# A change to a kernel

A Trainium2 kernel in Tile for eight cores. Each change is traced through the code before it is run; then its result is given, and at the end why.

## The inputs

From the reference program:

~~~python
D_MODEL = 1024
BATCH = 1
SEQ = 2048
DEPTH = 1
CONV_WIDTH = D_MODEL
CONV_K = 3
N_Q_HEADS = 16
N_KV_HEADS = 4
HEAD_DIM = 64
ATTN_WIDTH = N_Q_HEADS * HEAD_DIM
KV_WIDTH = N_KV_HEADS * HEAD_DIM
WINDOW = 128
BLOCK = 128
N_BRANCHES = 2
EPS = 1e-6
NEG_INF = -1e30
IN_SIZES = (CONV_WIDTH, CONV_WIDTH, CONV_WIDTH, CONV_WIDTH,
            ATTN_WIDTH, KV_WIDTH, KV_WIDTH, ATTN_WIDTH,
            N_BRANCHES * D_MODEL)
IN_COLS = sum(IN_SIZES)
SPLIT_POINTS = tuple(int(c) for c in np.cumsum(IN_SIZES)[:-1])
kernel_name = "hybrid_shortconv_swa_sink_gated_block"
_drawn_inputs = setup_float32
def setup_float32(seed: int = 0) -> dict:
    key = jax.random.key(0)
    ks = jax.random.split(key, 12)
    f32 = jnp.float32
    x = jax.random.normal(ks[0], (BATCH, SEQ, D_MODEL), f32)
    norm_g = 1.0 + 0.05 * jax.random.normal(ks[1], (DEPTH, D_MODEL), f32)
    w_in = jax.random.normal(ks[2], (DEPTH, D_MODEL, IN_COLS), f32) * D_MODEL ** -0.5
    conv_w = jax.random.normal(ks[3], (DEPTH, CONV_K, CONV_WIDTH), f32) * CONV_K ** -0.5
    q_norm_g = 1.0 + 0.05 * jax.random.normal(ks[4], (DEPTH, HEAD_DIM), f32)
    k_norm_g = 1.0 + 0.05 * jax.random.normal(ks[5], (DEPTH, HEAD_DIM), f32)
    sinks = 0.5 * jax.random.normal(ks[6], (DEPTH, N_Q_HEADS), f32)
    w_conv_out = jax.random.normal(ks[7], (DEPTH, CONV_WIDTH, D_MODEL), f32) * CONV_WIDTH ** -0.5
    w_attn_out = jax.random.normal(ks[8], (DEPTH, ATTN_WIDTH, D_MODEL), f32) * ATTN_WIDTH ** -0.5
    gate_b = 0.02 * jax.random.normal(ks[9], (DEPTH, N_BRANCHES * D_MODEL), f32)
    w_out = jax.random.normal(ks[10], (DEPTH, D_MODEL, D_MODEL), f32) * D_MODEL ** -0.5
    return {"x": x, "norm_g": norm_g, "w_in": w_in, "conv_w": conv_w,
            "q_norm_g": q_norm_g, "k_norm_g": k_norm_g, "sinks": sinks,
            "w_conv_out": w_conv_out, "w_attn_out": w_attn_out,
            "gate_b": gate_b, "w_out": w_out}
def setup_float32(seed=0):
    import zlib
    import numpy as np
    out = dict(_drawn_inputs(seed))
    spreads = {}
    factors = {'q_norm_g': 8.0, 'k_norm_g': 8.0, 'sinks': 200.0, 'gate_b': 8.0}
    for name, (base, spread) in spreads.items():
        noise = np.random.default_rng([zlib.crc32(name.encode()), seed]).standard_normal(out[name].shape)
        drawn = base * np.exp(spread * noise) if base else spread * noise
        out[name] = __import__('jax').numpy.asarray(drawn.astype(out[name].dtype))
    for name, factor in factors.items():
        out[name] = (out[name] * factor).astype(out[name].dtype)
    return out
def setup_inputs():
    return {k: jnp.asarray(v).astype(jnp.bfloat16) for k, v in setup_float32(0).items()}
~~~

## The kernel

This version passes the check below.

~~~python
import numpy as np
import concourse.bass as bass
import concourse.tile as tile
from concourse import mybir
from concourse.libnrt import (
    PhysicalAddress,
    get_dma_mask_from_physical,
    logical_to_physical_core_id,
)
F32 = mybir.dt.float32
BF16 = mybir.dt.bfloat16
U8 = mybir.dt.int8
ACT = mybir.ActivationFunctionType
ALU = mybir.AluOpType
AX = mybir.AxisListType
ENG = mybir.EngineType
NCORE = 8
D = 1024
S = 2048
R = S // NCORE
KT = D // 128
EPS = 1e-6
WARM = 4
def input_shard_spec():
    return {"x": (None, ("core_a", "core_b", "hbm"), None)}
def kernel(tc, ins, outs):
    nc = tc.nc
    out = outs[0]
    x = ins["x"][0]
    w_in = ins["w_in"][0]
    wco, wao, wo = ins["w_conv_out"][0], ins["w_attn_out"][0], ins["w_out"][0]
    tab = np.zeros((NCORE * 128, 2), np.float32)
    tab[:, 0] = 1.0
    tab[:128, 0] = 0.0
    tab[:128, 1] = -1e30
    tabt = nc.inline_tensor(tab, name="flagtab")
    from contextlib import ExitStack
    with ExitStack() as es:
        const = es.enter_context(tc.tile_pool(name="const", bufs=1))
        wpool = es.enter_context(tc.tile_pool(name="w", bufs=14))
        act = es.enter_context(tc.tile_pool(name="act", bufs=1))
        tmp = es.enter_context(tc.tile_pool(name="tmp", bufs=2))
        att = es.enter_context(tc.tile_pool(name="att", bufs=2))
        pmm = es.enter_context(tc.tile_pool(name="pmm", bufs=3, space=bass.MemoryType.PSUM))
        ps_ = es.enter_context(tc.tile_pool(name="ps", bufs=1, space=bass.MemoryType.PSUM))
        es.enter_context(tc.manual_schedule())
        def load_w(src, c0, name, eng=None, parts=1):
            t = wpool.tile([128, KT, 256], BF16, name=name, tag="w")
            n = KT // parts
            for i in range(parts):
                (eng or nc.sync).dma_start(out=t[:, i * n:(i + 1) * n, :],
                                           in_=src[i * n * 128:(i + 1) * n * 128, c0:c0 + 256].rearrange("(t p) c -> p t c", p=128))
            return t
        warm = const.tile([128, 512], BF16, name="warm")
        nc.vector.memset(warm[:], 0.0)
        small = const.tile([8, 128], BF16, name="small")
        nc.gpsimd.dma_start(out=small[0:8, :], in_=ins["norm_g"][0].rearrange("(t p) -> t p", p=128))
        wps = pmm.tile([128, 512], F32, name="wps", tag="mm")
        for _ in range(WARM):
            nc.tensor.matmul(wps[:], warm[:, 0:128], warm[:], start=True, stop=True)
        nc.tensor.matmul(wps[:, 0:192], warm[:, 0:128], warm[:, 0:192], start=True, stop=True)
        xn = [act.tile([128, D], BF16, name=f"x{b}") for b in range(2)]
        for i in range(2):
            nc.sync.dma_start(out=xn[0][:, i * 512:(i + 1) * 512], in_=x[0:128, i * 512:(i + 1) * 512])
        nc.sync.dma_start(out=xn[1][:], in_=x[128:256, :])
        wK = wpool.tile([128, KT, 256], BF16, name="wK", tag="w")
        def half_wk(eng, i):
            eng.dma_start(out=wK[:, i * 4:i * 4 + 4, :], in_=w_in[i * 512:(i + 1) * 512, 5120:5376].rearrange("(t p) c -> p t c", p=128))
        half_wk(nc.sync, 0)
        nc.scalar.preload_act_table(ACT.Exp)
        half_wk(nc.sync, 1)
        wV = load_w(w_in, 5376, "wV", parts=2)
        wq = {t0: load_w(w_in, 4096 + t0 * 128, f"wq{t0}", parts=2 if t0 == 0 else 1) for t0 in (0, 2, 4, 6)}
        xh = act.tile([128, 2, 256], BF16, name="xh")
        xq = act.tile([64, D], BF16, name="xq")
        pid = nc.sync.partition_id()
        flag = const.tile([128, 2], F32, name="flag")
        nc.sync.dma_start(out=flag[:], in_=tabt[bass.ds(pid * 128, 128), :])
        ident = const.tile([128, 128], BF16, name="ident")
        onesb = const.tile([128, 128], BF16, name="onesb")
        nc.gpsimd.memset(onesb[:], 1.0)
        nc.gpsimd.affine_select(ident[:], onesb[:], [[1, 128]], ALU.is_equal, 0.0, base=0, channel_multiplier=-1)
        mhalf = const.tile([128, 16], F32, name="mhalf")
        nc.vector.memset(mhalf[:], -0.5)
        bones = const.tile([128, 2], BF16, name="bones")
        nc.vector.memset(bones[:], 0.0)
        nc.vector.memset(bones[0:64, 0:1], 1.0)
        nc.vector.memset(bones[64:128, 1:2], 1.0)
        smallB = const.tile([42, 128], BF16, name="smallB")
        for i, nm_ in enumerate(("q_norm_g", "k_norm_g")):
            for c in range(2):
                nc.gpsimd.dma_start(out=smallB[40 + i:41 + i, c * 64:(c + 1) * 64], in_=ins[nm_][:, :])
        nc.gpsimd.dma_start(out=smallB[0:24, :], in_=ins["conv_w"][0].rearrange("k (t p) -> (k t) p", p=128))
        nc.gpsimd.dma_start(out=smallB[24:40, :], in_=ins["gate_b"][0].rearrange("(t p) -> t p", p=128))
        sink = const.tile([128, 16], BF16, name="sink")
        nc.gpsimd.dma_start(out=sink[:], in_=ins["sinks"][:, :].to_broadcast([128, 16]))
        mask = const.tile([128, 128], U8, name="mask")
        kvt = [act.tile([128, 784], BF16, name=f"kvt{b}") for b in range(3)]
        halo = tc.collective(replica_groups=[list(range(NCORE))], shared_outs=[kvt[0][:]], sems=1, stream="halo")
        hc = halo.__enter__()
        xr = act.tile([128, KT, 256], BF16, name="xr")
        xT = act.tile([128, KT, 258], BF16, name="xT")
        ss = const.tile([128, 2], F32, name="ss")
        ssh = const.tile([128, 2], F32, name="ssh")
        rm = const.tile([128, 2], F32, name="rm")
        rr = const.tile([128, 2], F32, name="rr")
        em = const.tile([128, 2, 2], F32, name="em")
        junk = tmp.tile([128, D], BF16, name="junk", tag="th")
        smallT = const.tile([128, 8], F32, name="smallT")
        ng = smallT
        nb = 5
        xt = {}
        def x_trans(b):
            pt = pmm.tile([128, KT, 128], BF16, name="pt", tag="mm")
            ptb = ps_.tile([128, 3, 128], BF16, name="ptb", tag=f"S{b}")
            for kt in range(KT):
                if b == 0 and kt == 4:
                    load_ng()
                nc.tensor.transpose(pt[:, kt, :] if kt < nb else ptb[:, kt - nb, :], xn[b][:, kt * 128:(kt + 1) * 128], ident[:])
            xt[b] = pt, ptb
        def load_ng():
            psm = ps_.tile([128, 8], BF16, name="psm", tag="PT")
            nc.tensor.transpose(psm[:], small[:], ident[0:8, 0:8])
            nc.vector.tensor_copy(smallT[:], psm[:])
        def x_evac(b):
            pt, ptb = xt[b]
            c = slice(b * 128, (b + 1) * 128)
            for k0, k1 in ((0, 2), (2, nb)):
                nc.vector.tensor_tensor(xr[:, k0:k1, c], pt[:, k0:k1, :], ng[:, k0:k1].unsqueeze(2).to_broadcast([128, k1 - k0, 128]), ALU.mult)
            for kt in range(nb, KT):
                nc.scalar.activation(xr[:, kt, c], ptb[:, kt - nb, :], ACT.Copy, scale=ng[:, kt:kt + 1])
        def x_rms(b):
            if b == 0:
                nc.vector.tensor_tensor(ss[:, 0:1], ssh[:, 0:1], ssh[:, 1:2], ALU.add)
            nc.vector.tensor_scalar(rm[:, b:b + 1], ss[:, b:b + 1], 1.0 / D, EPS, ALU.mult, ALU.add)
            nc.gpsimd.tensor_tensor(rr[:, b:b + 1], rm[:, b:b + 1], mhalf[:, 0:1], ALU.pow)
        def x_square(b):
            if b == 0:
                for i in range(2):
                    nc.scalar.activation(junk[:, i * 512:(i + 1) * 512], xn[0][:, i * 512:(i + 1) * 512], ACT.Square, accum_out=ssh[:, i:i + 1])
            else:
                nc.scalar.activation(junk[:], xn[b][:], ACT.Square, accum_out=ss[:, b:b + 1])
        def warm_pe(n, c):
            for _ in range(n):
                nc.tensor.matmul(wps[:, 0:c], warm[:, 0:128], warm[:, 0:c], start=True, stop=True)
        dg = [tmp.tile([128, 2, 128], BF16, name="dg", tag="dg") for b in range(2)]
        rhi = const.tile([128, 2], BF16, name="rhi")
        rsp = const.tile([128, 2, 2], F32, name="rsp")
        def x_split(b):
            i = slice(b, b + 1)
            nc.gpsimd.tensor_copy(rhi[:, i], rr[:, i])
            nc.gpsimd.tensor_copy(rsp[:, 0, i], rhi[:, i])
            nc.gpsimd.tensor_tensor(rsp[:, 1, i], rr[:, i], rsp[:, 0, i], ALU.subtract)
        def x_diag(b):
            for j in range(2):
                nc.vector.tensor_scalar(dg[b][:, j, :], ident[:], rsp[:, j, b:b + 1], None, ALU.mult)
        def x_scale(b):
            rbc = ps_.tile([128, 128], F32, name="rbc", tag="PT")
            for j in range(2):
                nc.tensor.matmul(rbc[:], onesb[:], dg[b][:, j, :], start=j == 0, stop=j == 1)
            nc.vector.tensor_tensor(xT[:, :, 2 + b * 128:130 + b * 128], xr[:, :, b * 128:(b + 1) * 128],
                                    rbc[:].unsqueeze(1).to_broadcast([128, KT, 128]), ALU.mult)
            if b == 1:
                nc.vector.tensor_copy(kvt[2][:, 768:784].rearrange("p (t c) -> p t c", c=2), xT[:, :, 256:258])
        k12 = pmm.tile([128, 2, 256], F32, name="k12", tag="mm")
        v12 = pmm.tile([128, 2, 256], F32, name="v12", tag="mm")
        def kv_mm(ps, w, b):
            for kt in range(KT):
                nc.tensor.matmul(ps[:, b, :], xr[:, kt, b * 128:(b + 1) * 128], w[:, kt, :], start=kt == 0, stop=kt == KT - 1)
        x_square(0)
        x_trans(0)
        x_evac(0)
        x_trans(1)
        x_evac(1)
        x_rms(0)
        x_square(1)
        kv_mm(k12, wK, 0)
        x_split(0)
        x_rms(1)
        x_split(1)
        nc.vector.tensor_scalar(em[:, 0], rm[:], EPS, None, ALU.mult)
        nc.vector.tensor_scalar(em[:, 1], rm[:], 64 * EPS, None, ALU.mult)
        nc.gpsimd.affine_select(mask[:], onesb[:], [[-1, 128]], ALU.is_ge, 0.0, base=0, channel_multiplier=1)
        kv_mm(k12, wK, 1)
        kraw = tmp.tile([128, 8, 64], F32, name="kraw", tag="kraw", bufs=1)
        ksq = tmp.tile([128, 8, 64], F32, name="ksq", tag="ksq", bufs=1)
        ks = const.tile([128, 2, 4], F32, name="ks")
        kn = tmp.tile([128, 8, 64], BF16, name="kn", tag="kn", bufs=1)
        k8 = k12[:].rearrange("p b (h d) -> p (b h) d", h=4)
        nc.scalar.activation(ksq[:], k8, ACT.Square)
        nc.vector.tensor_copy(kraw[:], k8)
        nc.vector.tensor_reduce(ks[:].rearrange("p b h -> p (b h)"), ksq[:], AX.X, ALU.add)
        for b in range(2):
            nc.vector.tensor_scalar(ks[:, b, :], ks[:, b, :], 1.0 / 64, em[:, 0, b:b + 1], ALU.mult, ALU.add)
        nc.gpsimd.tensor_tensor(ks[:], ks[:], mhalf[:, 0:8].rearrange("p (b h) -> p b h", b=2), ALU.pow)
        for b in range(2):
            x_diag(b)
        rk = ks[:].rearrange("p b h -> p (b h)").unsqueeze(2).to_broadcast([128, 8, 64])
        kv_mm(v12, wV, 0)
        kv_mm(v12, wV, 1)
        for b in range(2):
            nc.scalar.activation(kvt[b + 1][:, 512:768], v12[:, b, :], ACT.Copy, scale=rr[:, b:b + 1])
        def k_apply():
            for eng, h in ((nc.vector, slice(4, 8)), (nc.gpsimd, slice(0, 4))):
                eng.tensor_tensor(kn[:, h, :], kraw[:, h, :], rk[:, h, :], ALU.mult)
        tas = {}
        def k_trans():
            for b, tag in ((1, "S0"), (0, "S1")):
                ta = tas[b] = ps_.tile([128, 2, 128], BF16, name="ta", tag=tag)
                for j in range(2):
                    nc.tensor.transpose(ta[:, j, :], kn[:, b * 4 + 2 * j:b * 4 + 2 * j + 2, :].rearrange("a h d -> a (h d)"), ident[:])
        def k_evac():
            for e in range(2):
                for c in range(2):
                    for b in (1, 0):
                        dst = kvt[b + 1][c * 64:(c + 1) * 64, 0:512].rearrange("p (j e k) -> p e j k", e=2, k=128)[:, e]
                        src, g = tas[b][e * 64:(e + 1) * 64], gqk[e * 64:(e + 1) * 64, 0:1]
                        if b == 1:
                            nc.scalar.activation(dst, src, ACT.Copy, scale=g)
                        else:
                            nc.vector.tensor_scalar(dst, src, g, None, ALU.mult)
        def send_halo():
            for arm in tc.SwitchCoreId([ENG.Pool]):
                rank = arm.logical % NCORE
                dst = logical_to_physical_core_id(arm.logical - rank + (rank + 1) % NCORE, arm.node_id_4, trn_type="TRN2")
                pa = PhysicalAddress.from_phys(dst)
                m = get_dma_mask_from_physical(arm.pa.phys, dst)
                bits = [i for i in range(16) if m >> i & 1]
                m = sum(1 << i for i in bits[::len(bits) // 8])
                hc.remote_dma(kvt[0][:], kvt[2][:], remote_sem=hc.sems[0], pid=pa.pnc, routing_id=pa.rid, dma_engine_mask=m)
            hc.wait_inc(hc.sems[0], 8, acquire=[kvt[0][:]])
            halo.__exit__(None, None, None)
        def halo_cols():
            nc.vector.tensor_scalar(xT[:, :, 0:2], kvt[0][:, 768:784].rearrange("p (t c) -> p t c", c=2), flag[:, 0:1], None, ALU.mult)
        psb = const.tile([128, 42], F32, name="psb")
        hgb = const.tile([128, 16], F32, name="hgb")
        cw = psb[:, 0:24].rearrange("p (k t) -> p k t", k=3)
        gqk = const.tile([128, 1], F32, name="gqk")
        nsink = const.tile([128, 16], F32, name="nsink")
        def late_consts():
            psm2 = ps_.tile([128, 42], BF16, name="psm2", tag="S1")
            nc.tensor.transpose(psm2[:], smallB[:], ident[0:42, 0:42])
            nc.vector.tensor_copy(psb[:], psm2[:])
            nc.vector.tensor_tensor(gqk[:], psb[:, 40:41], psb[:, 41:42], ALU.mult)
        def later_consts():
            nc.vector.tensor_scalar(hgb[:], psb[:, 24:40], 0.5, None, ALU.mult)
            nc.vector.tensor_scalar(nsink[:], sink[:], -1.0, None, ALU.mult)
        own = slice(2, 258)
        def mm_tile(ps, w, i, rhs_t, cols):
            for kt in range(KT):
                nc.tensor.matmul(ps, w[:, kt, i * 128:(i + 1) * 128], rhs_t[:, kt, cols], start=kt == 0, stop=kt == KT - 1)
        pieces = []
        qT = act.tile([128, 8, 256], BF16, name="qT")
        sc = act.tile([128, 2, 16], F32, name="sc")
        q2s = {}
        def q_pair(t0):
            w = wq[t0]
            st = {}
            def p0():
                st["p"] = pmm.tile([128, 2, 256], F32, name="pq", tag="mm")
                mm_tile(st["p"][:, 0, :], w, 0, xr, slice(0, 256))
            def p1():
                mm_tile(st["p"][:, 1, :], w, 1, xr, slice(0, 256))
                p = t0 // 4
                if t0 % 4 == 0:
                    q2s[p] = tmp.tile([128, 4, 256], BF16, name="q2", tag="q2")
                nc.scalar.activation(q2s[p][:, t0 % 4:t0 % 4 + 2, :], st["p"][:], ACT.Square)
                nc.vector.tensor_copy(qT[:, t0:t0 + 2, :], st["p"][:])
            pieces.extend([p0, p1])
        def q_scale(p):
            psq = ps_.tile([128, 2, 4, 2], F32, name="psq", tag="PT")
            for b in range(2):
                for i in range(4):
                    nc.tensor.matmul(psq[:, b, i, :], q2s[p][:, i, b * 128:(b + 1) * 128], bones[:], start=True, stop=True)
            for b in (1, 0):
                qs = tmp.tile([128, 8], F32, name="qs", tag="qs", bufs=4)
                nc.vector.tensor_scalar(qs[:], psq[:, b].rearrange("p i g -> p (i g)"), em[:, 1, b:b + 1], None, ALU.add)
                qss[p, b] = qs
        qss = {}
        def q_pow(p, b):
            nc.gpsimd.tensor_tensor(sc[:, b, p * 8:(p + 1) * 8], qss[p, b][:], mhalf[:, 0:8], ALU.pow)
        sT = act.tile([128, 8, 256], BF16, name="sT")
        oG = act.tile([128, 8, 256], BF16, name="oG")
        def za_pair(t0):
            w = load_w(w_in, 5632 + t0 * 128, f"wza{t0}")
            st = {}
            def p0():
                st["p"] = pmm.tile([128, 2, 256], F32, name="pz", tag="mm")
                mm_tile(st["p"][:, 0, :], w, 0, xT, own)
            def p1():
                mm_tile(st["p"][:, 1, :], w, 1, xT, own)
                th = tmp.tile([128, 2, 256], F32, name="th", tag="th")
                nc.scalar.activation(th[:], st["p"][:], ACT.Tanh, scale=0.5)
                nc.vector.scalar_tensor_tensor(sT[:, t0:t0 + 2, :], th[:], 1.0, st["p"][:], ALU.add, ALU.mult)
            pieces.extend([p0, p1])
        mg = act.tile([128, KT, 256], BF16, name="mg")
        def attention(p, b, k):
            u = {}
            cols = slice(p * 8, (p + 1) * 8)
            def half(g):
                for q0, k0, k1 in ((0, 64, 128), (0, 0, 64)):
                    q1 = 128 if k0 else 64
                    dst, src = u["ssb"][q0:q1, g, :, k0:k1], u["ps"][g][q0:q1, :, k0:k1]
                    if b == 0:
                        nc.scalar.activation(dst, src, ACT.Identity, bias=flag[q0:q1, 1:2])
                    else:
                        nc.scalar.activation(dst, src, ACT.Copy)
                for q0, k0, k1 in ((0, 0, 64), (64, 64, 128)):
                    m = mask[q0:128, k0:k1].unsqueeze(1).to_broadcast([128 - q0, 4, 64])
                    nc.vector.copy_predicated(u["ssb"][q0:128, g, :, k0:k1], m, u["ps"][g][q0:128, :, 128 + k0:128 + k1])
            def s0():
                u["ssb"] = att.tile([128, 2, 4, 128], F32, name="ssb", tag="ssb")
                u["ps"] = [ps_.tile([128, 4, 256], F32, name=f"S{g}", tag=f"S{g}") for g in range(2)]
                for i in range(4):
                    g0 = (2 * p + i // 2) * 128
                    for part in (((0, 0, 0, 128), (1, 1, 0, 128)), ((0, 1, 0, 64), (1, 0, 64, 128))):
                        for qh, n, k0, k1 in part:
                            for c in range(2):
                                nc.tensor.matmul(u["ps"][c][qh * 64:(qh + 1) * 64, i, n * 128 + k0:n * 128 + k1],
                                                 qT[c * 64:(c + 1) * 64, p * 4 + i, b * 128 + qh * 64:b * 128 + (qh + 1) * 64],
                                                 kvt[b + n][c * 64:(c + 1) * 64, g0 + k0:g0 + k1], start=True, stop=True)
                half(0)
            def s1():
                half(1)
            def s2():
                mx = att.tile([128, 2, 4], F32, name="mx", tag="mx")
                nc.vector.tensor_reduce(mx[:], u["ssb"][:], AX.X, ALU.max)
                scv = sc[:, b, cols].rearrange("p (i g) -> p g i", g=2)
                nsv = nsink[:, cols].rearrange("p (i g) -> p g i", g=2)
                nm = u["nm"] = att.tile([128, 2, 4], F32, name="nm", tag="nm")
                nc.vector.scalar_tensor_tensor(nm[:], mx[:], -1.0, scv, ALU.mult, ALU.mult)
                nc.vector.tensor_tensor(nm[:], nm[:], nsv, ALU.min)
                u["es"] = att.tile([128, 2, 4], F32, name="es", tag="es")
                nc.vector.tensor_tensor(u["es"][:], nm[:], nsv, ALU.subtract)
            def ex(k):
                if k == 0:
                    nc.scalar.activation(u["es"][:], u["es"][:], ACT.Exp)
                    u["P"] = att.tile([128, 2, 4, 128], BF16, name="P", tag="P")
                    u["den"] = att.tile([128, 2, 4], F32, name="den", tag="den")
                for j in (2 * k, 2 * k + 1):
                    g, i = divmod(j, 4)
                    h = p * 8 + 2 * i + g
                    nc.scalar.activation(u["P"][:, g, i, :], u["ssb"][:, g, i, :], ACT.Exp, bias=u["nm"][:, g, i:i + 1],
                                         scale=sc[:, b, h:h + 1], accum_out=u["den"][:, g, i:i + 1])
            def s5():
                nc.vector.tensor_tensor(u["den"][:], u["den"][:], u["es"][:], ALU.add)
                rec = att.tile([128, 2, 4], F32, name="rec", tag="rec")
                nc.vector.reciprocal(rec[:], u["den"][:])
                u["Pn"] = att.tile([128, 2, 4, 128], BF16, name="Pn", tag="Pn")
                for g in range(2):
                    nc.gpsimd.tensor_tensor(u["Pn"][:, g], u["P"][:, g], rec[:, g].unsqueeze(2).to_broadcast([128, 4, 128]), ALU.mult)
            def s6():
                pt = ps_.tile([128, 8, 128], BF16, name="PT", tag="PT")
                for j in range(8):
                    nc.tensor.transpose(pt[:, j, :], u["Pn"][:, j // 4, j % 4, :], ident[:])
                pts = att.tile([128, 8, 128], BF16, name="pts", tag="pts")
                nc.scalar.activation(pts[:], pt[:], ACT.Copy)
                if k == 3:
                    u["pp"], u["pc"] = mg[:, :, 0:128], mg[:, :, 128:256]
                else:
                    for nm_ in ("pp", "pc"):
                        u[nm_] = att.tile([128, 8, 128], BF16, name=nm_, tag=nm_, bufs=3)[:]
                nc.gpsimd.affine_select(u["pp"], pts[:], [[0, 8], [-1, 128]], ALU.is_ge, 0.0, base=-1, channel_multiplier=1)
                nc.gpsimd.affine_select(u["pc"], pts[:], [[0, 8], [1, 128]], ALU.is_ge, 0.0, base=0, channel_multiplier=-1)
            def s7():
                pool, tag = ((ps_, "PT"), (ps_, "S0"), (ps_, "S1"), (pmm, "mm"))[k]
                po = pool.tile([128, 4, 128], F32, name="po", tag=tag)
                for g in range(2):
                    for n, pr in enumerate((u["pp"], u["pc"])):
                        for c in range(2):
                            nc.tensor.matmul(po[c * 64:(c + 1) * 64, 2 * g:2 * g + 2, :],
                                             kvt[b + n][:, 512 + (2 * p + g) * 64:512 + (2 * p + g + 1) * 64],
                                             pr[:, c * 4 + g * 2:c * 4 + g * 2 + 2, :], start=n == 0, stop=n == 1)
                nc.vector.tensor_tensor(oG[:, p * 4:(p + 1) * 4, b * 128:(b + 1) * 128], po[:],
                                        sT[:, p * 4:(p + 1) * 4, b * 128:(b + 1) * 128], ALU.mult)
            return [(0, s0), (1, s1), (2, s2), (4, lambda: ex(0)), (5, lambda: ex(1)), (6, lambda: ex(2)), (7, lambda: ex(3)),
                    (8, s5), (13, s6), (18, s7)]
        ycT = act.tile([128, KT, 256], BF16, name="ycT")
        cwt = {}
        def conv_tile(T):
            t = T % 2
            if t == 0:
                cwt["c"] = load_w(w_in, 2048 + T * 128, f"wc{T}")
                cwt["v"] = load_w(w_in, T * 128, f"wv{T}")
                cwt["b"] = load_w(w_in, 1024 + T * 128, f"wb{T}")
                cwt["z"] = load_w(w_in, 3072 + T * 128, f"wzc{T}")
            w = dict(cwt)
            st = {}
            def p0():
                pc = pmm.tile([128, 258], F32, name="pcc", tag="mm")
                mm_tile(pc[:], w["c"], t, xT, slice(0, 258))
                st["c"] = tmp.tile([128, 258], BF16, name="csb", tag="csb")
                nc.scalar.activation(st["c"][:], pc[:], ACT.Copy)
            def p1():
                pv = pmm.tile([128, 258], F32, name="pvv", tag="mm")
                mm_tile(pv[:], w["v"], t, xT, slice(0, 258))
                u = tmp.tile([128, 258], BF16, name="u", tag="u")
                nc.vector.tensor_tensor(u[:], st["c"][:], pv[:], ALU.mult)
                cv = st["cv"] = tmp.tile([128, 256], F32, name="cv", tag="cv")
                nc.vector.tensor_scalar(cv[:], u[:, 0:256], cw[:, 0, T:T + 1], None, ALU.mult)
                nc.vector.scalar_tensor_tensor(cv[:], u[:, 1:257], cw[:, 1, T:T + 1], cv[:], ALU.mult, ALU.add)
                nc.vector.scalar_tensor_tensor(cv[:], u[:, 2:258], cw[:, 2, T:T + 1], cv[:], ALU.mult, ALU.add)
            def p2():
                st["p"] = pmm.tile([128, 2, 256], F32, name="pbz", tag="mm")
                mm_tile(st["p"][:, 1, :], w["z"], t, xT, own)
                st["th"] = tmp.tile([128, 256], F32, name="thc", tag="thc")
            def p3():
                mm_tile(st["p"][:, 0, :], w["b"], t, xT, own)
                nc.scalar.activation(st["th"][:], st["p"][:, 1, :], ACT.Tanh, scale=0.5)
                zz = tmp.tile([128, 256], F32, name="zz", tag="zz")
                nc.vector.scalar_tensor_tensor(zz[:], st["th"][:], 1.0, st["p"][:, 1, :], ALU.add, ALU.mult)
                y1 = tmp.tile([128, 256], F32, name="y1", tag="y1")
                nc.vector.tensor_tensor(y1[:], st["cv"][:], st["p"][:, 0, :], ALU.mult)
                nc.gpsimd.tensor_tensor(ycT[:, T, :], y1[:], zz[:], ALU.mult)
            pieces.extend([p0, p1, p2, p3])
        gt = act.tile([128, KT, 2, 256], F32, name="gt")
        def gate_pair(a, t0):
            w = load_w(w_in, 6656 + a * 1024 + t0 * 128, f"wg{a}{t0}")
            st = {}
            def p0():
                st["p"] = pmm.tile([128, 2, 256], F32, name="pg", tag="mm")
                mm_tile(st["p"][:, 0, :], w, 0, xT, own)
            def p1():
                mm_tile(st["p"][:, 1, :], w, 1, xT, own)
                for j in range(2):
                    T = t0 + j
                    nc.scalar.activation(gt[:, T, a, :], st["p"][:, j, :], ACT.Tanh, scale=0.5, bias=hgb[:, a * 8 + T:a * 8 + T + 1])
            pieces.extend([p0, p1])
        hooks = {}
        def at(i, f):
            hooks.setdefault(i, []).append(f)
        at(0, k_apply)
        at(2, lambda: x_scale(1))
        at(2, late_consts)
        at(4, k_trans)
        at(4, lambda: q_scale(0))
        at(4, k_evac)
        at(4, lambda: q_pow(0, 1))
        at(5, lambda: x_scale(0))
        at(6, later_consts)
        at(6, send_halo)
        at(8, lambda: q_scale(1))
        at(8, lambda: q_pow(1, 1))
        at(8, lambda: q_pow(0, 0))
        at(9, lambda: q_pow(1, 0))
        at(14, halo_cols)
        for k, (p, b) in enumerate(((0, 1), (1, 1), (0, 0), (1, 0))):
            steps = attention(p, b, k)
            for j, (dt_, f) in enumerate(steps):
                at(52 if j == len(steps) - 1 else 7 + 9 * k + dt_, f)
        builders = [lambda t=t: q_pair(t) for t in (0, 2, 4, 6)] + [lambda t=t: za_pair(t) for t in (0, 2, 4, 6)]
        for step in "G0 G1 C0 C1 G2 C2 C3 G3 C4 C5 G4 C6 G5 C7 G6 G7".split():
            n = int(step[1])
            builders.append((lambda n=n: conv_tile(n)) if step[0] == "C" else (lambda n=n: gate_pair(n // 4, n % 4 * 2)))
        done = 0
        def run_until(n):
            nonlocal done
            while done < min(n, len(pieces)):
                pieces[done]()
                for f in hooks.get(done, []):
                    f()
                done += 1
        phase2 = {}
        def load_phase2():
            phase2["co"] = [load_w(wco, i * 256, f"wco{i}") for i in range(4)]
            phase2["ao"] = [load_w(wao, i * 256, f"wao{i}") for i in range(4)]
            phase2["o"] = [load_w(wo, i * 256, f"wo{i}") for i in range(4)]
        for bd in builders:
            bd()
        load_phase2()
        for i in range(2):
            nc.sync.dma_start(out=xh[i * 64:(i + 1) * 64], in_=x[128:192, :].rearrange("r (q i c) -> i r q c", i=2, c=256)[i])
        nc.sync.dma_start(out=xq[:], in_=x[192:256, :])
        run_until(len(pieces))
        osb = act.tile([128, D], BF16, name="osb")
        osh = act.tile([128, 2, 256], BF16, name="osh")
        osq = act.tile([64, D], BF16, name="osq")
        recv = act.tile([128, NCORE - 1, D], BF16, name="recv")
        rech = act.tile([128, NCORE - 1, 2, 2, 256], BF16, name="rech")
        def merge(r0, nr, T0, n):
            cols = slice(r0, r0 + nr)
            py = pmm.tile([128, n, 2, nr], F32, name="py", tag="mm")
            for j in range(n):
                for a, (w, src) in enumerate(((phase2["co"], ycT), (phase2["ao"], oG))):
                    mm_tile(py[:, j, a, :], w[(T0 + j) // 2], (T0 + j) % 2, src, cols)
            mm_ = tmp.tile([128, n, 2, nr], BF16, name="mm_", tag="mm_")
            nc.vector.scalar_tensor_tensor(mm_[:], gt[:, T0:T0 + n, :, cols], 1.0, py[:], ALU.add, ALU.mult)
            nc.vector.tensor_tensor(mg[:, T0:T0 + n, cols], mm_[:, :, 0, :], mm_[:, :, 1, :], ALU.add)
        def proj(h):
            po = pmm.tile([128, 512], F32, name="pout", tag="mm")
            for i in range(2):
                for kt in range(KT):
                    nc.tensor.matmul(po[:, i * 256:(i + 1) * 256], mg[:, kt, 0:128], phase2["o"][2 * h + i][:, kt, :],
                                     start=kt == 0, stop=kt == KT - 1)
            nc.vector.scalar_tensor_tensor(osb[:, h * 512:(h + 1) * 512], po[:], 0.25, xn[0][:, h * 512:(h + 1) * 512], ALU.mult, ALU.add)
        def proj_half(po, q, r0, n, kts):
            for kt in kts:
                for i in range(2):
                    c0 = (2 * q + i) * n
                    nc.tensor.matmul(po[i * 64:(i + 1) * 64, :], mg[:, kt, r0:r0 + 64], phase2["o"][c0 // 256][:, kt, c0 % 256:c0 % 256 + n],
                                     start=kt == 0, stop=kt == KT - 1)
        def half_tile(n):
            return pmm.tile([128, n], F32, name="pouth", tag="mm")
        def evac_quarter(po, c):
            for i in range(2):
                cols = slice(c * 256 + i * 128, c * 256 + (i + 1) * 128)
                nc.vector.scalar_tensor_tensor(osq[:, cols], po[i * 64:(i + 1) * 64, :], 0.25, xq[:, cols], ALU.mult, ALU.add)
        def quarter(c):
            return rech[(c % 2) * 64:(c % 2 + 1) * 64, :, 1, c // 2, :]
        with tc.collective(replica_groups=[list(range(NCORE))], shared_outs=[recv[:], rech[:]], sems=7) as cc:
            for T0, n in ((0, 2), (2, 2), (4, 2), (6, 1), (7, 1)):
                merge(0, 128, T0, n)
            for h in range(2):
                proj(h)
            for k in range(2):
                for T0, n in ((0, 4), (4, 2), (6, 1), (7, 1)):
                    merge(128 + 64 * k, 64, T0, n)
                if k == 0:
                    for q in range(2):
                        po = half_tile(256)
                        proj_half(po, q, 128, 256, range(KT))
                        nc.vector.scalar_tensor_tensor(osh[:, q, :], po[:], 0.25, xh[:, q, :], ALU.mult, ALU.add)
                else:
                    first = [half_tile(128) for _ in range(2)]
                    for q, kts in ((0, range(7)), (1, range(3)), (0, (7,)), (1, range(3, 8))):
                        proj_half(first[q], q, 192, 128, kts)
                    for q in range(4):
                        po = first[q] if q < 2 else ps_.tile([128, 128], F32, name="poutq", tag=f"S{q - 2}")
                        if q >= 2:
                            proj_half(po, q, 192, 128, range(KT))
                        evac_quarter(po, q)
            for h in range(2):
                nc.scalar.dma_start(out=out[0, 0:128, h * 512:(h + 1) * 512], in_=osb[:, h * 512:(h + 1) * 512])
            for q in range(2):
                nc.scalar.dma_start(out=out[0, 128:192, q * 512:(q + 1) * 512].rearrange("r (i c) -> i r c", i=2), in_=osh[:, q, :])
            pieces_ = [(recv[:, :, h * 512:(h + 1) * 512], [(recv[:, :, h * 512:(h + 1) * 512], osb[:, h * 512:(h + 1) * 512])]) for h in range(2)]
            pieces_ += [(rech[:, :, 0], [(rech[:, :, 0, q, :], osh[:, q, :]) for q in range(2)])]
            pieces_ += [(quarter(c), [(quarter(c), osq[:, c * 256:(c + 1) * 256])]) for c in range(4)]
            rows = out[0, R:, :].rearrange("(r p) c -> p r c", p=R)
            for arm in tc.SwitchCoreId([ENG.Pool, ENG.SP]):
                rank = arm.logical % NCORE
                base = arm.logical - rank
                dst = logical_to_physical_core_id(base, arm.node_id_4, trn_type="TRN2")
                if rank == 0:
                    cc.wait_entry_barrier(synchronizes=[recv[:], rech[:]])
                    tot = sum(bin(get_dma_mask_from_physical(
                        logical_to_physical_core_id(base + r, arm.node_id_4, trn_type="TRN2"), dst)).count("1") for r in range(1, 8))
                    for j, (rcv, sends) in enumerate(pieces_):
                        if j == 3:
                            nc.sync.dma_start(out=out[0, 192:256, 0:768], in_=osq[:, 0:768])
                        cc.wait_inc(cc.sems[j], tot * len(sends), acquire=[rcv])
                        if j < 2:
                            nc.sync.dma_start(out=rows[0:128, :, j * 512:(j + 1) * 512], in_=rcv)
                        elif j == 2:
                            for q in range(2):
                                for i in range(2):
                                    c0 = q * 512 + i * 256
                                    nc.sync.dma_start(out=rows[128:192, :, c0:c0 + 256], in_=rech[i * 64:(i + 1) * 64, :, 0, q, :])
                        else:
                            nc.sync.dma_start(out=rows[192:256, :, (j - 3) * 256:(j - 2) * 256], in_=rcv)
                else:
                    pa = PhysicalAddress.from_phys(dst)
                    m = get_dma_mask_from_physical(arm.pa.phys, dst)
                    for j, (rcv, sends) in enumerate(pieces_):
                        for d, src in sends:
                            cc.remote_dma(d[:, rank - 1], src, remote_sem=cc.sems[j],
                                          pid=pa.pnc, routing_id=pa.rid, dma_engine_mask=m)
            nc.gpsimd.dma_start(out=out[0, 192:256, 768:1024], in_=osq[:, 768:1024])
~~~

## The check

Each version is built for the chip and then run in the instruction-level simulator with its race detector on. The run must end, and the outputs must be finite and agree with the reference within bounds. A version can fail by a data race, a semaphore race, a deadlock, NaN or inf, wrong values, a read of memory that it has not written, or a refusal by the build. The simulator fills memory that was never written with NaN and refuses most reads of bytes that still belong to an earlier tile. Tile gives a tile its slot at its first write; tiles of one tag take their slots in the order in which the code first writes them, while other ready work may be reordered; a deadlock over slots is found when the kernel is built. The race detector takes semaphore waits and drains, with what follows from them, as order. Queue order serves between TensorE's matmuls and transposes, except in the row-tile case below; on another engine it does not order a compute instruction's write after an earlier compute instruction's read, whatever the distance. It also counts as data races, when nothing orders them, two engines on one PSUM bank and 32-partition quadrant, reads included; two matmuls from different row tiles of one tiling mode into one bank and quadrant; and two Pool instructions in which different Q7 cores both read or both write the same 16 partitions, the cores being counted from each operand's start partition. A wait on an engine's compute instruction covers its earlier compute instructions. Most reads of SBUF or PSUM bytes last written under another tensor's name are refused, padding included.

## Change 1, to the kernel above

~~~diff
--- before.py
+++ after.py
@@ -355,26 +355,31 @@
                     nc.tensor.transpose(pt[:, j, :], u["Pn"][:, j // 4, j % 4, :], ident[:])
                 pts = att.tile([128, 8, 128], BF16, name="pts", tag="pts")
                 nc.scalar.activation(pts[:], pt[:], ACT.Copy)
-                if k == 3:
-                    u["pp"], u["pc"] = mg[:, :, 0:128], mg[:, :, 128:256]
-                else:
-                    for nm_ in ("pp", "pc"):
-                        u[nm_] = att.tile([128, 8, 128], BF16, name=nm_, tag=nm_, bufs=3)[:]
-                nc.gpsimd.affine_select(u["pp"], pts[:], [[0, 8], [-1, 128]], ALU.is_ge, 0.0, base=-1, channel_multiplier=1)
-                nc.gpsimd.affine_select(u["pc"], pts[:], [[0, 8], [1, 128]], ALU.is_ge, 0.0, base=0, channel_multiplier=-1)
-            def s7():
+                pr = u["pr"] = att.tile([128, 3, 8, 64], BF16, name="pr", tag="pr", bufs=4)
+                for j, r0, r1, q0, base, up in ((0, 0, 128, 0, -1, -1), (1, 0, 128, 64, 64, 1), (2, 0, 64, 0, 0, 1), (2, 64, 128, 64, -1, -1)):
+                    nc.gpsimd.affine_select(pr[r0:r1, j], pts[r0:r1, :, q0:q0 + 64], [[0, 8], [up, 64]], ALU.is_ge, 0.0,
+                                            base=base, channel_multiplier=-up)
+            def v_of(n, g):
+                return kvt[b + n][:, 512 + (2 * p + g) * 64:512 + (2 * p + g + 1) * 64]
+            def s7a():
                 pool, tag = ((ps_, "PT"), (ps_, "S0"), (ps_, "S1"), (pmm, "mm"))[k]
-                po = pool.tile([128, 4, 128], F32, name="po", tag=tag)
+                u["po"] = pool.tile([128, 4, 128], F32, name="po", tag=tag)
                 for g in range(2):
-                    for n, pr in enumerate((u["pp"], u["pc"])):
+                    for n in range(2):
                         for c in range(2):
-                            nc.tensor.matmul(po[c * 64:(c + 1) * 64, 2 * g:2 * g + 2, :],
-                                             kvt[b + n][:, 512 + (2 * p + g) * 64:512 + (2 * p + g + 1) * 64],
-                                             pr[:, c * 4 + g * 2:c * 4 + g * 2 + 2, :], start=n == 0, stop=n == 1)
-                nc.vector.tensor_tensor(oG[:, p * 4:(p + 1) * 4, b * 128:(b + 1) * 128], po[:],
+                            nc.tensor.matmul(u["po"][c * 64:(c + 1) * 64, 2 * g:2 * g + 2, n * 64:(n + 1) * 64], v_of(n, g),
+                                             u["pr"][:, n, c * 4 + g * 2:c * 4 + g * 2 + 2, :], start=g == n == 0, stop=False)
+            def s7b():
+                for g in range(2):
+                    for n in range(2):
+                        r = slice((1 - n) * 64, (2 - n) * 64)
+                        for c in range(2):
+                            nc.tensor.matmul(u["po"][c * 64:(c + 1) * 64, 2 * g:2 * g + 2, r], v_of(n, g)[r],
+                                             u["pr"][r, 2, c * 4 + g * 2:c * 4 + g * 2 + 2, :], start=False, stop=g == n == 1)
+                nc.vector.tensor_tensor(oG[:, p * 4:(p + 1) * 4, b * 128:(b + 1) * 128], u["po"][:],
                                         sT[:, p * 4:(p + 1) * 4, b * 128:(b + 1) * 128], ALU.mult)
             return [(0, s0), (1, s1), (2, s2), (4, lambda: ex(0)), (5, lambda: ex(1)), (6, lambda: ex(2)), (7, lambda: ex(3)),
-                    (8, s5), (13, s6), (18, s7)]
+                    (8, s5), (13, s6), (52, s7a), (53, s7b)]
         ycT = act.tile([128, KT, 256], BF16, name="ycT")
         cwt = {}
         def conv_tile(T):
@@ -444,10 +449,16 @@
         at(8, lambda: q_pow(0, 0))
         at(9, lambda: q_pow(1, 0))
         at(14, halo_cols)
+        late = {52: [], 53: []}
         for k, (p, b) in enumerate(((0, 1), (1, 1), (0, 0), (1, 0))):
-            steps = attention(p, b, k)
-            for j, (dt_, f) in enumerate(steps):
-                at(52 if j == len(steps) - 1 else 7 + 9 * k + dt_, f)
+            for dt_, f in attention(p, b, k):
+                if dt_ in late:
+                    late[dt_].append(f)
+                else:
+                    at(7 + 9 * k + dt_, f)
+        for fs in late.values():
+            for f in fs:
+                at(52, f)
         builders = [lambda t=t: q_pair(t) for t in (0, 2, 4, 6)] + [lambda t=t: za_pair(t) for t in (0, 2, 4, 6)]
         for step in "G0 G1 C0 C1 G2 C2 C3 G3 C4 C5 G4 C6 G5 C7 G6 G7".split():
             n = int(step[1])
~~~

### Trace

1. The diff, in order.
   - `s6`: tiles `pp`, `pc` (bufs=3) and the `mg` alias for k=3 go. In their place is `pr` [128,3,8,64] BF16, bufs=4, filled by four Pool `affine_select` calls that read `pts`.
   - `v_of(n, g)`: slices the V columns 512:768 of `kvt[b+n]`.
   - `s7a`: allocates `po` (one PSUM bank; tag PT, S0, S1 or mm) and issues K=128 matmuls into 64-column pieces, with one start per `c`.
   - `s7b`: issues K=64 matmuls on rows 64:128 (n=0) or 0:64 (n=1) into the same `po`, then the `oG` multiply.
   - Step list and hooks: `s7a` of all four units runs at hook 52, then `s7b` of all four.

2. Space. `pr` is 3·8·64·2 = 3072 bytes, times 4 = 12288 per partition. The removed pair was 2 tags · 3 · 2048 = 12288. The sum is unchanged, so nothing new presses on SBUF.

3. Is every byte of `pr` written before `s7a` and `s7b` read it? Entries j=0 and j=1 are written on rows 0:128. Entry j=2 is written on rows 0:64 by the third call and 64:128 by the fourth. `s7b` reads `pr[r, 2]` with r = 64:128 (n=0) and 0:64 (n=1). All of it is covered under the name `pr`.

4. Are the masks the right ones? The old predicates are: previous block keeps k−q−1 ≥ 0, current block keeps q−k ≥ 0.
   - Call 1, q in 0..63: −1 + k − q, the previous block.
   - Call 2, q = 64 + q': 64 + q' − k, the current block.
   - Call 3, rows 0..63, q in 0..63: q − k, the current block.
   - Call 4, rows 64.., q = 64 + q': −1 + k' − q'. With k' counted from row 64 it gives k > q, the previous block. This holds if the channel counts from the operand's start; the printed lines do not settle that.
   
   Missing quarters: for q<64 and current, k≥64 never survives, so rows 0:64 suffice. For q≥64 and previous, k must exceed 64, so rows 64:128 suffice. The split is exact.

5. Do `s7a` and `s7b` pair the right V rows? `s7a` n=0 writes columns 0:64 from `kvt[b]` and `pr[:,0]` (previous); n=1 writes columns 64:128 from `kvt[b+1]` and `pr[:,1]` (current). `s7b` n=0 has r=64:128: columns 64:128, `kvt[b]` rows 64:128. n=1 has r=0:64: columns 0:64, `kvt[b+1]` rows 0:64. `v_of(n, g)[r]` and `u["pr"][r, ...]` start on the same partition. The arithmetic matches the old sum.

6. Does the single start harm the accumulation? `start=g == n == 0` is true only at g=0, n=0, once for each `c`. For c=0 it clears the bits of the bank over partitions 0..63, for c=1 over 64..127. The later g,n pieces lie on other columns, find clear bits and overwrite. All 4·128 columns are covered: g=0 takes i 0:2, g=1 takes 2:4, n takes the two 64-column halves. `s7b` then adds with `start=False`. This is the first of the two idioms that the Trainium skill's PSUM page allows for groups sharing a bank, so the bits are sound.

7. Slots. The `po` tiles go to PT, S0, S1 and mm for k=0..3, first written at hook 52 in that order. The four live at once have four different tags, and each k's read follows in the same hook. The `pr` tiles are four live with bufs=4: the first `pr` is written at piece 20, the last at 7+27+13=47, and all are read from 52 on. No tile waits on a later one of its own tag.

8. Does TensorE queue order cover `s7b`? For k=0 its first four matmuls are:
   - g=0 n=0 c=0: rows 64:128, output partitions 0:64, columns 64:128 of i 0:2.
   - g=0 n=0 c=1: rows 64:128, output partitions 64:128.
   - g=0 n=1 c=0: rows 0:64, output partitions 0:64, columns 0:64.
   - g=0 n=1 c=1: rows 0:64, output partitions 64:128.
   
   Each has K=64 and M=64, so one tiling mode, with row tile 64 for n=0 and row tile 0 for n=1. The first and third hit the same bank and quadrants 0 and 1; the second and fourth hit quadrants 2 and 3. The columns differ, but the PSUM page of the Trainium skill says that different row tiles may not access one bank at once, and that such writes raise a collision. Queue order does not serve across row tiles, and no line places a wait between the n=0 and n=1 matmuls. The passing `s0` also uses two row tiles, but it writes `u["ps"][c]`, a separate tile per `c`, hence separate banks. Here `u["po"]` is one 2 KiB bank. The pair is unordered, and it recurs for g=1 and for every k.

9. Pool, fourth `affine_select`: `pts[64:128, :, 64:128]` starts at partition 64, so counted from there core 0 takes 64..79. Call 2 reads `pts[0:128, :, 64:128]` from partition 0, so core 4 takes 64..79. Calls 1 and 2 likewise write partitions 64..79 of `pr` from core 4 and call 4 writes them from core 0, to different bytes. Calls 2 and 4 only read `pts`, and the slices of `pr` written are disjoint, so no data dependency orders calls 2 and 4. The check counts two Pool instructions whose different cores both read the same 16 partitions as a data race. Call 3 starts at 0 and agrees with call 1. The GPSIMD page of the Trainium skill states that consecutive Pool instructions are not a barrier between cores, so order on the queue does not close this.

10. Remaining places. `oG`'s multiply reads `u["po"]` after `s7b`, a tracked read across engines. For k=3, `mg` is no longer used as scratch, so its first writer is now `merge`, which covers all KT rows of columns 0:128 before `proj` reads them, and of columns 128:256 before `proj_half` does. That closes.

11. Weighing. Values, bits, space and slots hold, apart from the channel base of call 4, which stays open. Two pairs that no printed line orders stand on every schedule: call 4 against call 2 on Pool (step 9), and the row tiles 64 and 0 of `s7b` in one bank and quadrant (step 8). Both are data races in the check's terms if nothing else orders them; the Pool pair comes earlier, and the PSUM pair is the more certain. A data race is the expected first failure.

Verdict before the run: it fails with a data race (chance of passing: 4 in 100).

### Result

The version failed with a data race.

~~~text
concourse.bass_interp.WorkerRaceCondition: Worker process crashed during simulation: 1 (exit code 1), 2 (exit code 1), 3 (exit code 1), 4 (exit code 1), 5 (exit code 1), 6 (exit code 1), 7 (exit code 1), 8 (exit code 1)
Worker 1 raised bass_rust.PsumBankConflict: PSUM bank conflict (core 0): PE WRITE(po_1884) and the earlier PE WRITE(po_1884) both use PSUM bank 5, partitions 0-31, and nothing orders them: the earlier instruction is PE instruction #1392 and engine PE is only synchronized with PE instructions through #1294. PSUM collision: two Tensor Engine matmuls from different row tiles (stationary operands at SBUF partitions 64 and 0, tiling mode 64x64) write the same PSUM bank quadrant (partitions 0-63 and 0-63) without ordering. The PE array runs different row tiles of one tiling mode concurrently; on trn [cut]
Prior Instruction I-1920 :  PE Matmult out=[dt.float32@po_1884_set+64:[[512, 64], [128, 2], [1, 64]]] in=[dt.bfloat16@pr_1298_set+99328:[[1536, 64], [1, 128]], dt.bfloat16@kvt1_175_set+50688:[[784, 64], [1, 64]]] start_tensor_calc=False stop_tensor_calc=False tile_size=(64, 64) tile_position=(64, 0) ldweights=False  layer=timed_kernel
Current Instruction I-1922 :  PE Matmult out=[dt.float32@po_1884_set:[[512, 64], [128, 2], [1, 64]]] in=[dt.bfloat16@pr_1298_set+1024:[[1536, 64], [1, 128]], dt.bfloat16@kvt2_176_set+512:[[784, 64], [1, 64]]] start_tensor_calc=False stop_tensor_calc=False tile_size=(64, 64) tile_position=(0, 0) ldweights=False  layer=timed_kernel
Prior Instruction Traceback:
File "kernel.py", line 485, in kernel
run_until(len(pieces))
File "kernel.py", line 472, in run_until
f()
File "kernel.py", line 377, in s7b
nc.tensor.matmul(u["po"][c * 64:(c + 1) * 64, 2 * g:2 * g + 2, r], v_of(n, g)[r],
Current 
~~~

## Trying a fix

Step 8 found this collision: I-1920 is the matmul of `s7b` with n=0 (stationary at partition 64, columns from 64), I-1922 the one with n=1 (partition 0), both into `po_1884`, bank 5. Step 9 also names a Pool pair, which the message does not report. Each row-tile switch needs a wait, and here the Pool operands are given one start.

~~~diff
--- before.py
+++ after.py
@@ -357,5 +357,5 @@
                 nc.scalar.activation(pts[:], pt[:], ACT.Copy)
                 pr = u["pr"] = att.tile([128, 3, 8, 64], BF16, name="pr", tag="pr", bufs=4)
-                for j, r0, r1, q0, base, up in ((0, 0, 128, 0, -1, -1), (1, 0, 128, 64, 64, 1), (2, 0, 64, 0, 0, 1), (2, 64, 128, 64, -1, -1)):
+                for j, r0, r1, q0, base, up in ((0, 0, 128, 0, -1, -1), (1, 0, 128, 64, 64, 1), (2, 0, 128, 64, -65, -1), (2, 0, 64, 0, 0, 1)):
                     nc.gpsimd.affine_select(pr[r0:r1, j], pts[r0:r1, :, q0:q0 + 64], [[0, 8], [up, 64]], ALU.is_ge, 0.0,
                                             base=base, channel_multiplier=-up)
@@ -370,15 +370,14 @@
                             nc.tensor.matmul(u["po"][c * 64:(c + 1) * 64, 2 * g:2 * g + 2, n * 64:(n + 1) * 64], v_of(n, g),
                                              u["pr"][:, n, c * 4 + g * 2:c * 4 + g * 2 + 2, :], start=g == n == 0, stop=False)
-            def s7b():
+            def s7b(n):
+                r = slice((1 - n) * 64, (2 - n) * 64)
+                oc = slice(b * 128 + (1 - n) * 64, b * 128 + (2 - n) * 64)
                 for g in range(2):
-                    for n in range(2):
-                        r = slice((1 - n) * 64, (2 - n) * 64)
-                        for c in range(2):
-                            nc.tensor.matmul(u["po"][c * 64:(c + 1) * 64, 2 * g:2 * g + 2, r], v_of(n, g)[r],
-                                             u["pr"][r, 2, c * 4 + g * 2:c * 4 + g * 2 + 2, :], start=False, stop=g == n == 1)
-                nc.vector.tensor_tensor(oG[:, p * 4:(p + 1) * 4, b * 128:(b + 1) * 128], u["po"][:],
-                                        sT[:, p * 4:(p + 1) * 4, b * 128:(b + 1) * 128], ALU.mult)
+                    for c in range(2):
+                        nc.tensor.matmul(u["po"][c * 64:(c + 1) * 64, 2 * g:2 * g + 2, r], v_of(n, g)[r],
+                                         u["pr"][r, 2, c * 4 + g * 2:c * 4 + g * 2 + 2, :], start=False, stop=True)
+                nc.vector.tensor_tensor(oG[:, p * 4:(p + 1) * 4, oc], u["po"][:, :, r], sT[:, p * 4:(p + 1) * 4, oc], ALU.mult)
             return [(0, s0), (1, s1), (2, s2), (4, lambda: ex(0)), (5, lambda: ex(1)), (6, lambda: ex(2)), (7, lambda: ex(3)),
-                    (8, s5), (13, s6), (52, s7a), (53, s7b)]
+                    (8, s5), (13, s6), (52, s7a), (53, lambda: s7b(0)), (54, lambda: s7b(1))]
         ycT = act.tile([128, KT, 256], BF16, name="ycT")
         cwt = {}
@@ -450,5 +449,5 @@
         at(9, lambda: q_pow(1, 0))
         at(14, halo_cols)
-        late = {52: [], 53: []}
+        late = {52: [], 53: [], 54: []}
         for k, (p, b) in enumerate(((0, 1), (1, 1), (0, 0), (1, 0))):
             for dt_, f in attention(p, b, k):
~~~

The VectorE multiply of columns 64:128 waits for row tile 64. Row tile 0 then waits for that read, because Tile keeps two engines on one bank apart, so the tiles are ordered. All Pool operands now start at partition 0; base -65 keeps k > q, and the last call overwrites rows 0:64. Slots and bytes stay the same. The main risks are the read between accumulations and whether that bank dependency covers disjoint columns. Chance of passing: 80 in 100.

The patched version stopped with an error in the simulator.

~~~text
concourse.bass_interp.WorkerFailure: Worker process crashed during simulation: 1 (exit code 1), 2 (exit code 1), 3 (exit code 1), 4 (exit code 1), 5 (exit code 1), 6 (exit code 1), 7 (exit code 1), 8 (exit code 1)
Worker 1 raised RuntimeError: I-1922: start=False matmul into po_1884 outside an open accumulation group in that PSUM bank (none started, already stopped, or the data belongs to another group): missing start=True?
(The other workers' errors are in this exception's `raised`, and on stderr.)
~~~

### A second try, on top of the first

The first try's patch fell short. Its cause stands, as no collision stops the run now, but its `stop=True` on every matmul of `s7b` brought a new error. By the numbering of the first run, I-1922 is likely the third matmul of `s7b(0)` for k=0: g=1, c=0. The g=0, c=0 matmul had already closed the group of that bank and those partitions, and g=1 goes on with `start=False`. Stopping only at n=1 would leave the group open over the VectorE read between the halves. The columns 64:128 need only `s7a` with n=1 and `s7b` with n=0, the columns 0:64 only the other two. So each half can have a group of its own, opened at g=0 of `s7a`, closed at g=1 of `s7b`, and read before the next start clears the bank's bits.

~~~diff
--- before.py
+++ after.py
@@ -362,12 +362,12 @@
             def v_of(n, g):
                 return kvt[b + n][:, 512 + (2 * p + g) * 64:512 + (2 * p + g + 1) * 64]
-            def s7a():
-                pool, tag = ((ps_, "PT"), (ps_, "S0"), (ps_, "S1"), (pmm, "mm"))[k]
-                u["po"] = pool.tile([128, 4, 128], F32, name="po", tag=tag)
+            def s7a(n):
+                if n == 1:
+                    pool, tag = ((ps_, "PT"), (ps_, "S0"), (ps_, "S1"), (pmm, "mm"))[k]
+                    u["po"] = pool.tile([128, 4, 128], F32, name="po", tag=tag)
                 for g in range(2):
-                    for n in range(2):
-                        for c in range(2):
-                            nc.tensor.matmul(u["po"][c * 64:(c + 1) * 64, 2 * g:2 * g + 2, n * 64:(n + 1) * 64], v_of(n, g),
-                                             u["pr"][:, n, c * 4 + g * 2:c * 4 + g * 2 + 2, :], start=g == n == 0, stop=False)
+                    for c in range(2):
+                        nc.tensor.matmul(u["po"][c * 64:(c + 1) * 64, 2 * g:2 * g + 2, n * 64:(n + 1) * 64], v_of(n, g),
+                                         u["pr"][:, n, c * 4 + g * 2:c * 4 + g * 2 + 2, :], start=g == 0, stop=False)
             def s7b(n):
                 r = slice((1 - n) * 64, (2 - n) * 64)
@@ -376,8 +376,8 @@
                     for c in range(2):
                         nc.tensor.matmul(u["po"][c * 64:(c + 1) * 64, 2 * g:2 * g + 2, r], v_of(n, g)[r],
-                                         u["pr"][r, 2, c * 4 + g * 2:c * 4 + g * 2 + 2, :], start=False, stop=True)
+                                         u["pr"][r, 2, c * 4 + g * 2:c * 4 + g * 2 + 2, :], start=False, stop=g == 1)
                 nc.vector.tensor_tensor(oG[:, p * 4:(p + 1) * 4, oc], u["po"][:, :, r], sT[:, p * 4:(p + 1) * 4, oc], ALU.mult)
             return [(0, s0), (1, s1), (2, s2), (4, lambda: ex(0)), (5, lambda: ex(1)), (6, lambda: ex(2)), (7, lambda: ex(3)),
-                    (8, s5), (13, s6), (52, s7a), (53, lambda: s7b(0)), (54, lambda: s7b(1))]
+                    (8, s5), (13, s6), (52, lambda: s7a(1)), (53, lambda: s7b(0)), (54, lambda: s7a(0)), (55, lambda: s7b(1))]
         ycT = act.tile([128, KT, 256], BF16, name="ycT")
         cwt = {}
@@ -449,5 +449,5 @@
         at(9, lambda: q_pow(1, 0))
         at(14, halo_cols)
-        late = {52: [], 53: [], 54: []}
+        late = {52: [], 53: [], 54: [], 55: []}
         for k, (p, b) in enumerate(((0, 1), (1, 1), (0, 0), (1, 0))):
             for dt_, f in attention(p, b, k):
~~~

Every `start=False` matmul now falls between a start and the stop on its own partitions, and each half is read after its stop. The second group begins in `s7a(0)` after the VectorE read of the first, which also orders row tile 0 behind row tile 64. Tiles, matmul counts and sums stay as they were. What remains is the bank dependency over disjoint columns, and a fault in the parts not yet run. Chance of passing: 84 in 100.

The patched version passed the check.

The run confirms the patched version as a whole; it was not run on a chip. The patch cures the row-tile fault. It gives up issuing all the K=128 matmuls before the first K=64 one, any overlap of the two row tiles within a unit, and the single multiply. No run tested the Pool hunk alone. That no collision stopped the first try's run did not show that its cause stood: by the numbering it stopped in `s7b(0)` of k=0, before any matmul of row tile 0. The passing run is what bears the cause out. "Each row-tile switch needs a wait" is too wide: it holds for row tiles of one tiling mode within one bank and quadrant, where a drain serves too, and `s0` switches row tiles over separate banks.

## Why change 1 failed

The check's own rule decides the case: queue order serves between TensorE instructions, except across row tiles of one tiling mode in one bank and quadrant. Before the change each matmul of `s7` took all 128 rows, so no row tiles differed.

The first try added a fault of its own. Under the simulator's group check a stop closes the accumulation group of a bank on the partitions written, whatever columns it covered, and a `start=False` matmul there that is under this check is refused until a new start. On trn2 the stop flag has no observable effect, so this refusal belongs to the check; the unordered row tiles are what a chip would meet.

A chip would be harmed: the PSUM page measured error 1004 for such a pair at four or more columns per matmul, and these write 128.

The trace in hindsight. The forecast was right. Step 8 decided it: it found the pair that the message reports.

Step 9's Pool pair was not reported, although those calls precede `s7b` in the code, and those of k=0 had likely run, since the matmuls named read their `pr`. The message does not show whether a wait ordered the Pool calls or whether the detector objects to them, so step 11's "on every schedule" is borne out for the PSUM pair alone. The patched version has no such pair, as its four `affine_select` calls start at partition 0.

Step 4 left the channel base of call 4 open. The runs do not settle it, because the patched version replaces that call by one from partition 0 with base -65.

To carry over. When a matmul is split along its contraction into row slices that accumulate in one PSUM tile, compare the start partitions of the operands: slices of one tiling mode at 64 and 0 are different row tiles, which queue order does not keep apart in one bank and quadrant. A read between them by another engine can supply the order. If a group is stopped before that read, the simulator's group check asks for a new start in the next part, and that start clears the written-bits of the whole bank in those quadrants, so the sums of the first part must be complete by then.
